# Transformer block stack: gMLP, attention, convolution branches and two SwiGLU feed-forwards

A Trainium2 kernel in raw Bass, and a series of changes to it. Each change is traced through the code, then its result is given.

The weights arrive as numbered slots: the sync engine loads each into a ring in `raw`, the scalar engine writes its rounded `hi` part into `split`, the gpsimd engine writes the remainder `lo`, and the tensor engine multiplies in three passes, `hi`·`hi`, `hi`·`lo` and `lo`·`hi`. The semaphores `hi_ready`, `lo_ready` and `slot_done` each count one per slot and order this chain, and a ring place is refilled only after the count of the slot that used it. The vector engine takes the sums out of PSUM, applies the norm factor, and keeps the residual in `xres`; it gets the squared sums for norms 1 to 5 through `sq_buf`, `sq_acc` and the tensor engine's `norm_sums`. The stages run as A slots, pair stages, a first `gate_up` and `down`, the convolution and gating slots from `S_CD`, and a second `gate_up` and `down`. Further semaphores such as `lin_ready`, `cd_used` and `dn_used` free PSUM banks and hand data between engines.

## The inputs

The reference program's inputs, by name, type and shape:

~~~text
x: float32 [1, 512, 1024]
ab_norm_g: float32 [1, 1024]
ab_w_in: float32 [1, 1024, 5632]
sgu_norm_g: float32 [1, 512]
sgu_norm_b: float32 [1, 512]
sgu_w: float32 [1, 4, 128, 128]
sgu_bias: float32 [1, 4, 128]
q_norm_g: float32 [1, 3, 64]
k_norm_g: float32 [1, 3, 64]
ab_w_out: float32 [1, 1024, 1024]
cd_norm_g: float32 [1, 1024]
cd_w_in: float32 [1, 1024, 2560]
conv_c_w: float32 [1, 31, 512]
conv_c_b: float32 [1, 512]
c_ln_g: float32 [1, 512]
c_ln_b: float32 [1, 512]
conv_d_w: float32 [1, 3, 512]
cd_w_out: float32 [1, 1024, 1024]
ffn_norm_g: float32 [2, 1024]
ffn_w_gate: float32 [2, 1024, 2816]
ffn_w_up: float32 [2, 1024, 2816]
ffn_w_down: float32 [2, 2816, 1024]
~~~

## The kernel

This version passes the check below. Parts that the changes do not touch are left out, as marked.

~~~python
from contextlib import ExitStack
import concourse.bass as bass
from concourse import mybir
F32 = mybir.dt.float32
F32R = mybir.dt.float32r
I32 = mybir.dt.int32
ALU = mybir.AluOpType
ACT = mybir.ActivationFunctionType
P = 128
T = 512
D = 1024
KD = D // P
FF = 2816
NF = FF // P
TB = T // P
HALF = NF // 2
PAIRS = 4
NB_SLOTS = 9
A_SLOTS = 8
AB_SLOTS = A_SLOTS + NB_SLOTS * PAIRS + NB_SLOTS
GU_SLOTS = 2 * NF
DN_SLOTS = 2 * KD
CD_SLOTS = 20
CDO_SLOTS = 8
C_TAPS = 31
D_TAPS = 3
KEYS = T + 2 * P
EPS = 1e-6
MAGIC = 1597463007.0
BIG = 3.0e38
S_PAIR = A_SLOTS
S_FFN0 = AB_SLOTS
S_DN0 = S_FFN0 + GU_SLOTS
S_CD = S_DN0 + DN_SLOTS
S_FFN1 = S_CD + CD_SLOTS + CDO_SLOTS
S_DN1 = S_FFN1 + GU_SLOTS
V_QK = 0
V_AB, V_F0, V_CD, V_F1 = 6, 14, 22, 30
V_CW = 38
V_CB = V_CW + 4 * C_TAPS
V_LG = V_CB + 4
V_LB = V_LG + 4
V_DW = V_LB + 4
V_N = V_DW + 4 * D_TAPS
C_ID = 0
C_HM = 128
C_1024 = 130
C_512 = 131
C_AVG = 132
C_N = C_AVG + 128
MISC = 2
SC = 3
PT = 5
OB = 7
STAT, BC = 7, 6
def build(nc, x_cls, x_nat, w_ab, w_dn0, w_cd, w_dn1, vecs_d, consts_d, rows_d, sguw_d, masks_d, rope_d, out):
    with ExitStack() as ctx:
        def alloc(c, name, shape, dt=F32):
            return c.enter_context(nc.sbuf_tensor(name, shape, dt))
        def sem(name):
            return ctx.enter_context(nc.semaphore(name))
# ... lines 62 to 119 left out
        ps = ctx.enter_context(nc.psum_tensor("ps", [P, 8, T], F32))
# ... lines 121 to 148 left out
        def raw_ab(s):
            return raw[:, (s % 3) * KD * P:(s % 3 + 1) * KD * P]
        def raw_late(q, tiles):
            return raw[:, (q % 4) * HALF * P:((q % 4) * HALF + tiles) * P]
        def hi_lo_ab(s):
            o = (s % 3) * 16 * P
            return split[:, o:o + KD * P], split[:, o + KD * P:o + 2 * KD * P]
        def hi_lo_late(q, tiles):
            o = (q % 2) * 22 * P
            return split[:, o:o + tiles * P], split[:, o + tiles * P:o + 2 * tiles * P]
        def natural(ap):
            return ap.rearrange("p (i r) -> p r i", r=TB)
        def classes(ap):
            return ap.rearrange("p (r i) -> p r i", r=TB)
        block = ctx.enter_context(nc.Block())
        @block.sync
        def _(sp):
            def load(dst, src, s_):
                sp.dma_start(dst, src).then_inc(s_, 16)
            def slot(dram, index, dst, s_):
                load(dst, dram[index, :, :] if isinstance(index, int) else
                     dram[bass.ds(index, 1), :, :].rearrange("a p n -> p (a n)"), s_)
            slot(w_ab, 0, raw_ab(0), raw3[0])
            load(vecs[:], vecs_d, vecs_loaded)
            for k in range(KD):
                load(xres[:, k, :], x_cls[:, k, :], x_loaded[k])
                if k in (3, 7):
                    s = k // 4 + 1
                    slot(w_ab, s, raw_ab(s), raw3[s])
            load(consts[:], consts_d, const_loaded)
            load(sguw[:], sguw_d, a_loaded)
            load(rows[:], rows_d, a_loaded)
            load(rope[:], rope_d, rope_loaded)
            with sp.Fori(1, 6) as i:
                for b in range(3):
                    sp.wait_ge(lo_ready, 3 * i + (b - 2))
                    slot(w_ab, 3 * i + b, raw_ab(b), raw3[b])
            sp.wait_ge(xg_ready, KD)
            sp.wait_ge(sq_used, KD)
            load(xres[:], x_nat, xnat_loaded)
            sp.wait_ge(cat_l, 4)
            load(masks[:], masks_d, masks_loaded)
            with sp.Fori(6, 17) as i:
                for b in range(3):
                    sp.wait_ge(lo_ready, 3 * i + (b - 2))
                    slot(w_ab, 3 * i + b, raw_ab(b), raw3[b])
            for s in (51, 52):
                sp.wait_ge(lo_ready, s - 2)
                slot(w_ab, s, raw_ab(s), raw3[s % 3])
            def phase(dram, start, n, tiles, at, skip=0):
                with sp.Fori(skip, n // 4) as i:
                    for b in range(4):
                        sp.wait_ge(lo_ready, 4 * i + (start + b - 3))
                        slot(dram, 4 * i + (at + b), raw_late(b, tiles), raw4[b])
            sp.wait_ge(lo_ready, AB_SLOTS)
            for b in range(4):
                slot(w_ab, AB_SLOTS + b, raw_late(b, KD), raw4[b])
            phase(w_ab, S_FFN0, GU_SLOTS, KD, AB_SLOTS, skip=1)
            phase(w_dn0, S_DN0, DN_SLOTS, HALF, 0)
            phase(w_cd, S_CD, CD_SLOTS + CDO_SLOTS + GU_SLOTS, KD, 0)
            phase(w_dn1, S_DN1, DN_SLOTS, HALF, 0)
            with sp.Fori(0, KD) as n:
                sp.wait_ge(dn_used, n + (KD + 1))
                sp.dma_start(out[bass.ds(n, 1), :, :].rearrange("a p t -> p (a t)"),
                             xres[:, bass.ds(n, 1), :].rearrange("p a t -> p (a t)")).then_inc(stored, 16)
            sp.wait_ge(stored, 16 * KD)
        @block.gpsimd
        def _(pool):
            pool.wait_ge(a_loaded, 32)
            pool.affine_select(out=sguw[:], in_=sguw[:], compare_op=ALU.is_ge, fill=0.0, base=0,
                               pattern=[[0, 4], [1, P]], channel_multiplier=-1).then_inc(sguw_masked, 1)
            def lo_part(s, src, hi_lo):
                hi, lo = hi_lo
                pool.wait_ge(hi_ready, s + 1)
                pool.tensor_tensor(lo, src, hi.bitcast(F32), ALU.subtract).then_inc(lo_ready, 1)
            with pool.Fori(0, 17) as i:
                for b in range(3):
                    lo_part(3 * i + b, raw_ab(b), hi_lo_ab(b))
            for s in (51, 52):
                lo_part(s, raw_ab(s), hi_lo_ab(s))
            def lo_phase(start, n, tiles):
                with pool.Fori(0, n // 4) as i:
                    for b in range(4):
                        lo_part(4 * i + (start + b), raw_late(b, tiles), hi_lo_late(b, tiles))
            lo_phase(S_FFN0, GU_SLOTS, KD)
            lo_phase(S_DN0, DN_SLOTS, HALF)
            d = 1
            for q in range(20):
                lo_part(S_CD + q, raw_late(q, KD), hi_lo_late(q, KD))
                for _ in range(2 if q >= 3 else 0):
                    if d < C_TAPS:
                        pool.wait_ge(prod_ready, d + 1)
                        if d > 1:
                            pool.wait_ge(prod_added, d - 1)
                        pool.tensor_tensor(c_acc[:, 0, d:T], c_acc[:, 0, d:T], prods[:, d % 3, 0:T - d], ALU.add)\
                            .then_inc(prod_added, 1)
                        d += 1
            assert d == C_TAPS
            lo_phase(S_CD + 20, CDO_SLOTS + GU_SLOTS, KD)
            lo_phase(S_DN1, DN_SLOTS, HALF)
        @block.scalar
        def _(act):
            def hi_late(s, q, tiles, fills):
                act.wait_ge(raw4[q % 4], fills)
                act.wait_ge(slot_done, s - 1)
                act.activation(hi_lo_late(q, tiles)[0], raw_late(q, tiles), ACT.Copy).then_inc(hi_ready, 1)
            def x_hi(k, col):
                gain = vecs[:, col + k:col + k + 1]
                act.activation(xg_hi[:, k, :], xres[:, k, :], ACT.Identity, scale=gain).then_inc(xh_ready, 1)
            def x_square(k, h, m):
                if m >= 2:
                    act.wait_ge(sq_used, m - 1)
                act.activation(sq_buf[:, h, :], xres[:, k, :], ACT.Square).then_inc(sq_ready, 1)
            def first_hi(s):
                act.wait_ge(raw3[s], 16)
                act.activation(hi_lo_ab(s)[0], raw_ab(s), ACT.Copy).then_inc(hi_ready, 1)
            first_hi(0)
            act.wait_ge(vecs_loaded, 16)
            for k in range(KD):
                act.wait_ge(x_loaded[k], 16)
                x_hi(k, V_AB)
                if k == 4:
                    first_hi(1)
            for k in range(KD):
                x_square(k, k % 2, k)
            for j in range(A_SLOTS):
                s = j + 2
                act.wait_ge(raw3[s % 3], 16 * (s // 3 + 1))
                if s >= 3:
                    act.wait_ge(slot_done, s - 2)
                act.activation(hi_lo_ab(s)[0], raw_ab(s), ACT.Copy).then_inc(hi_ready, 1)
                act.wait_ge(a_lin, j + 1)
                dst = vg[:, j, :] if j < 4 else u[:, j - 4, :]
                act.activation(natural(dst), classes(tmp[:, j % 2, :]), ACT.Gelu).then_inc(gelu_done, 1)
            def attention_softmax(j, n):
                act.wait_ge(scores_used, n + 1)
                act.activation(prob[:], sm[:], ACT.Exp, bias=nmax[:, j % 2:j % 2 + 1], scale=-1.0,
                               accum_out=den[:, j % 2:j % 2 + 1]).then_inc(exp_done, 1)
            def probs_out(j, n):
                act.wait_ge(pt_ready, n + 1)
                if j:
                    act.wait_ge(pv_done, n)
                act.activation(prob_t[:], probsT, ACT.Copy).then_inc(pt_out, 1)
            def concat_hi(index, f_count, src):
                act.wait_ge(cat_f, f_count)
                act.activation(cat_hi[:, index, :] if isinstance(index, int) else
                               cat_hi[:, bass.ds(index, 1), :].rearrange("p a t -> p (a t)"),
                               src, ACT.Copy).then_inc(cat_h, 1)
            def pair_stage(st, attn, proj=True):
                for j in range(NB_SLOTS):
                    n = 8 * (st - 1) + j
# ... lines 300 to 304 left out
                    if not (isinstance(st, int) and s + 2 >= AB_SLOTS):
                        act.wait_ge(raw3[(j + 1) % 3], 16 * (3 * st + (S_PAIR + j + 2) // 3 + 1))
                        act.wait_ge(slot_done, s)
                        act.activation(hi_lo_ab(j + 1)[0], raw_ab(j + 1), ACT.Copy).then_inc(hi_ready, 1)
                    if proj:
                        if not attn and j == 6:
                            for g in range(4):
                                concat_hi(g, g + 1, tmp[:, g % 2, :])
                        act.wait_ge(slot_done, s + 1)
                        bank = MISC if j == 8 else j % 2
                        if j < 6:
# ... lines 316 to 322 left out
                            else:
                                act.wait_ge(sq_used, KD)
                            act.activation(sq_buf[:, j % 2, :], ps[:, bank, :], ACT.Square).then_inc(qkv_used, 1)
                        else:
                            if j == 6 and attn:
# ... lines 328 to 338 left out
                x_hi(k, V_F0)
            hi_late(S_FFN0 + 1, 1, KD, 16)
            for k in range(KD):
                x_square(k, k % 2, KD + k)
            def gate_up(s0, q0, f0, next_tiles):
                hi_late(s0 + 2, 2, KD, 16 * (q0 // 4 + 1))
                def body(i, last):
                    for h in range(2):
                        f = 2 * i + (f0 + h)
                        for e in range(2):
                            b = 2 * h + e + 3
                            tiles = next_tiles if last and b >= 4 else KD
                            hi_late(4 * i + (s0 + b), b % 4, tiles, 64 * 0 + 16 * (i + (q0 // 4 + b // 4 + 1)))
                            if e == 0:
                                act.wait_ge(lin_ready, f + 1)
                                act.activation(g_act[:, 0, :], tmp[:, 0, :], ACT.Silu).then_inc(silu_done, 1)
                                act.wait_ge(h_f, f + 1)
                                dst = h_hi[:, f - f0, :] if isinstance(i, int) else \
                                    h_hi[:, bass.ds(2 * i + h, 1), :].rearrange("p a t -> p (a t)")
                                act.activation(dst, g_act[:, 1, :], ACT.Copy).then_inc(h_h, 1)
                n = GU_SLOTS // 4
                with act.Fori(0, n - 1) as i:
                    body(i, False)
                body(n - 1, True)
            def down(s1, q1, col=None, m0=0):
                def body(i, last):
                    for b in range(3, 7):
                        tiles = HALF if b == 3 or not last else KD
                        if b == 3 or not last or col is not None:
                            hi_late(4 * i + (s1 + b), b % 4, tiles, 16 * (i + (q1 // 4 + b // 4 + 1)))
                        if col is not None and b in (3, 5):
                            n = 2 * i + (b - 3) // 2
                            act.wait_ge(dn_used, n + 1)
                            x_hi(n, col)
                            x_square(n, (b - 3) // 2, n + m0)
                        if last and b == 5:
                            break
                for i in range(DN_SLOTS // 4):
                    body(i, i == DN_SLOTS // 4 - 1)
            gate_up(S_FFN0, 0, 0, HALF)
            down(S_DN0, GU_SLOTS, V_CD, 2 * KD)
            q_cd = GU_SLOTS + DN_SLOTS
            n_cat = 0
            products = [0]
            def pool_tap():
                d = products[0]
                if d == C_TAPS:
                    return
                w = V_CW + C_TAPS - 1 - d
                if d == 0:
                    act.wait_ge(c_ready, 1)
                    act.activation(c_acc[:, 0, :], c_in[:, 0, :], ACT.Identity, scale=vecs[:, w:w + 1],
                                   bias=vecs[:, V_CB:V_CB + 1]).then_inc(prod_ready, 1)
                else:
                    if d > 3:
                        act.wait_ge(prod_added, d - 3)
                    act.activation(prods[:, d % 3, :], c_in[:, 0, :], ACT.Identity, scale=vecs[:, w:w + 1])\
                        .then_inc(prod_ready, 1)
                products[0] += 1
            for q in range(CD_SLOTS + CDO_SLOTS):
                hi_late(S_CD + q + 2, (q + 2) % 4, KD, 16 * ((q_cd + q + 2) // 4 + 1))
                if q < 8 and q % 2:
                    i = q // 2
                    act.wait_ge(cd_used, 2 * i + 2)
                    act.activation(c_sig[:, i % 2, :], c_gate[:, i % 2, :], ACT.Sigmoid).then_inc(cgate_act, 1)
                if 1 <= q < 17:
                    for _ in range(2):
                        pool_tap()
                if q >= 24:
                    for k in (2 * (q - 24), 2 * (q - 24) + 1):
                        act.wait_ge(cd_used, 28 + k + 1)
                        x_hi(k, V_F1)
                        x_square(k, k % 2, 3 * KD + 4 + k)
                if 8 <= q < 20 and (q - 8) % 3 == 2:
                    act.wait_ge(ccat_f, n_cat + 1)
                    act.activation(ccat_hi[:, 4 + n_cat, :], d_out[:, n_cat % 2, :], ACT.Copy).then_inc(ccat_h, 1)
                    n_cat += 1
                if q == 21:
                    for i in range(4):
                        act.wait_ge(xc_ready, i + 1)
                        act.wait_ge(sq_used, 3 * KD + i - 1)
                        act.activation(sq_buf[:, i % 2, :], c_acc[:, i, :], ACT.Square).then_inc(sq_ready, 1)
                if q == 22:
                    for i in range(4):
                        act.wait_ge(cn_ready, i + 1)
                        act.activation(c_in[:, i, :], c_acc[:, i, :], ACT.Silu, scale=vecs[:, V_LG + i:V_LG + i + 1],
                                       bias=vecs[:, V_LB + i:V_LB + i + 1]).then_inc(csilu_done, 1)
                        act.wait_ge(csilu_done, i + 1)
                        act.activation(ccat_hi[:, i, :], c_in[:, i, :], ACT.Copy).then_inc(ccat_h, 1)
# ... lines 428 to 431 left out
        def _(pe):
            def passes(out_, hi, lo, t, m_hi, m_lo, first, last):
                w_hi, w_lo = hi[:, t * P:(t + 1) * P], lo[:, t * P:(t + 1) * P]
                pe.matmul(out_, w_hi, m_hi, start=first, stop=False)
                pe.matmul(out_, w_hi, m_lo, start=False, stop=False)
                return pe.matmul(out_, w_lo, m_hi, start=False, stop=last)
            def project(s, hi_lo, bank, act_hi, act_lo, kts=range(KD), ready=None):
                pe.wait_ge(lo_ready, s + 1)
                for t, k in enumerate(kts):
                    if ready is not None:
                        pe.wait_ge(ready[0], ready[1] + k + 1)
                    last = passes(ps[:, bank, :], *hi_lo, t, act_hi[:, k, :], act_lo[:, k, :], t == 0,
                                  t == len(kts) - 1)
                last.then_inc(slot_done, 1)
            def norm_sums(which, mean_col):
                pe.wait_ge(sq_used, (8, 16, 24, 28, 36)[which - 1])
                for r in range(TB):
                    last = pe.matmul(ps[:, STAT, r:r + 1], sq_acc[:, r * P:(r + 1) * P],
                                     consts[:, mean_col:mean_col + 1], start=True, stop=True)
                last.then_inc(stat_ready, 1)
            def norm_spread(which):
                pe.wait_ge(rstd_tok, which)
                for r in range(TB):
                    last = pe.transpose(ps[:, BC, r * P:(r + 1) * P],
                                        rstd_t[:, r:r + 1].to_broadcast([P, P]), ident)
                last.then_inc(bc_ready, 1)
            def norm(which, mean_col=C_1024):
                norm_sums(which, mean_col)
                norm_spread(which)
            for j in range(A_SLOTS):
                if j >= 5:
                    pe.wait_ge(a_lin, j - 4)
                project(j, hi_lo_ab(j), j % 5, xg_hi, xg_lo, ready=(xg_ready, 0) if j == 0 else None)
                if j == 1:
                    pe.wait_ge(const_loaded, 16)
                    norm(1)
            def score(j, n):
                h, r = divmod(j, TB)
                rows_ = slice(64 * h, 64 * h + 64)
                cls = slice(r * P, (r + 1) * P)
                if j:
                    pe.wait_ge(scores_used, n)
                pe.matmul(scores[:, 0:T], qk_cur[rows_, 0, cls], qk_cur[rows_, 1, :], start=True, stop=True)
                pe.matmul(scores[:, T:T + P], qk_cur[rows_, 2, cls], qk_cur[rows_, 3, cls], start=True, stop=True)
                pe.matmul(scores[:, T + P:KEYS], qk_cur[rows_, 4, cls], qk_cur[rows_, 5, cls], start=True, stop=True)\
                    .then_inc(scores_ready, 1)
            def turn(n):
                pe.wait_ge(probs_ready, n + 1)
                for c in range(KEYS // P):
                    last = pe.transpose(probsT[:, c * P:(c + 1) * P], prob[:, c * P:(c + 1) * P], ident)
                last.then_inc(pt_ready, 1)
            def weigh(j, n):
                h, r = divmod(j, TB)
                pe.wait_ge(pt_out, n + 1)
                blocks = [(0, c) for c in range(TB)] + [(1, r), (2, r)]
                for c, (g, blk) in enumerate(blocks):
                    last = pe.matmul(ps[64 * h:64 * h + 64, OB, r * P:(r + 1) * P],
                                     v_cur[:, g, blk, 64 * h:64 * h + 64], prob_t[:, c * P:(c + 1) * P],
                                     start=(c == 0), stop=(c == len(blocks) - 1))
                last.then_inc(pv_done, 1)
            def misc_done_before(k):
                pe.wait_ge(misc_used, k)
            def turn_v(g, st, k):
                misc_done_before(k)
                if g == 0:
                    pe.wait_ge(qkv_used, 9 * st)
                for r in range(TB):
                    last = pe.transpose(ps[:, MISC, r * P:(r + 1) * P], v_raw[:, g, r * P:(r + 1) * P], ident)
                last.then_inc(misc_ready, 1)
            def head_sums(b, k, st):
                misc_done_before(k)
                pe.wait_ge(qkv_used, 9 * st + 2 * b + 2)
                for t in range(2):
                    for r in range(TB):
                        c = (t * TB + r) * 2
                        last = pe.matmul(ps[:, MISC, c:c + 2], sq_buf[:, t, r * P:(r + 1) * P],
                                         consts[:, C_HM:C_HM + 2], start=True, stop=True)
                last.then_inc(misc_ready, 1)
            def head_spread(b, t, k, st):
                misc_done_before(k)
                pe.wait_ge(rq_ready, 3 * st + b + 1)
                for r in range(TB):
                    c = (t * TB + r) * 2
                    last = pe.transpose(ps[:, MISC, r * P:(r + 1) * P],
                                        wide[:, c * 64:(c + 2) * 64], ident)
                last.then_inc(misc_ready, 1)
            def pair_stage(st, attn, proj=True):
                base = misc_base(st, attn)
                nv = 3 if attn else 0
                for j in range(NB_SLOTS):
# ... lines 522 to 534 left out
                    if proj:
# ... lines 536 to 546 left out
                        else:
                            pe.wait_ge(a_lin, 6 + j)
                        project(s, hi_lo_ab(S_PAIR + j), MISC if j == 8 else j % 2, xg_hi, xg_lo)
                    if not proj and j < 8:
# ... lines 551 to 556 left out
                    if proj and not attn and j == 0:
                        pe.wait_ge(gelu_done, 4)
                        pe.wait_ge(a_lin, A_SLOTS)
                        for c in range(TB):
                            for g in range(4):
# ... lines 562 to 569 left out
                    if proj and not attn and j == 5:
                        pe.wait_ge(ln_ready, 4)
                        pe.wait_ge(sguw_masked, 1)
                        for g in range(4):
                            for c in range(TB):
# ... lines 575 to 577 left out
                    if attn and j >= 1:
                        if j == 1:
                            pe.wait_ge(misc_used, base + 3)
                            pe.wait_ge(cat_f, 3 + st)
                        weigh(j - 1, n - 1)
# ... lines 583 to 590 left out
            for n in range(KD):
                pe.wait_ge(out_used, max(KD, 6 + n))
                last = passes(ps[:, n % 3, :], hi, lo, n, cat_hi[:, KD - 1, :], cat_lo[:, KD - 1, :], True, True)
                last.then_inc(out_ready if n < KD - 1 else slot_done, 1)
            def gate_up(s0, q0, f0, which):
                def body(i, first):
                    for b in range(4):
                        if not first:
                            pe.wait_ge(up_used if b % 2 else lin_ready, 2 * i + (f0 + b // 2 - 1))
                        elif b == 0:
                            pe.wait_ge(*((out_used, 2 * KD) if which == 2 else (cd_used, CD_SLOTS + 2 * CDO_SLOTS)))
                        project(4 * i + (s0 + b), hi_lo_late(b, KD), b, xg_hi, xg_lo,
                                ready=(xg_ready, xg_base[which]) if first and b == 0 else None)
                        if first and b == 1:
                            norm(norm_index[which])
                body(0, True)
                with pe.Fori(1, GU_SLOTS // 4) as i:
                    body(i, False)
            xg_base = {2: KD, 3: 2 * KD, 4: 3 * KD}
            norm_index = {2: 2, 3: 3, 4: 5}
            def down(s1, f0, n0):
                def body(i, first):
                    for b in range(4):
                        bank = 4 + b // 2
                        hi, lo = hi_lo_late(b, HALF)
                        s_ = 4 * i + (s1 + b)
                        pe.wait_ge(lo_ready, s_ + 1)
                        if not first and b % 2 == 0:
                            pe.wait_ge(dn_used, 2 * i + (n0 + b // 2 - 1))
                        for t in range(HALF):
                            k = (b % 2) * HALF + t
                            if first and b < 2:
                                pe.wait_ge(h_ready, f0 + k + 1)
                            last = passes(ps[:, bank, :], hi, lo, t, h_hi[:, k, :], h_lo[:, k, :], k == 0,
                                          k == NF - 1)
                        last.then_inc(slot_done, 1)
                body(0, True)
                with pe.Fori(1, DN_SLOTS // 4) as i:
                    body(i, False)
            gate_up(S_FFN0, 0, 0, 2)
            down(S_DN0, 0, 0)
            e = 0
            pe.wait_ge(dn_used, KD)
            for q in range(CD_SLOTS):
                if e >= 6:
                    pe.wait_ge(cd_used, e - 5)
                project(S_CD + q, hi_lo_late(q, KD), e % 6, xg_hi, xg_lo, ready=(xg_ready, 2 * KD) if q == 0 else None)
                e += 1
                if q == 1:
                    norm(3)
            def out_slot(m, half):
                nonlocal e
                q = CD_SLOTS + m
                hi, lo = hi_lo_late(q, KD)
                pe.wait_ge(lo_ready, S_CD + q + 1)
                for n in range(2):
                    pe.wait_ge(cd_used, e - 5)
                    for t in range(4):
                        last = passes(ps[:, e % 6, :], hi, lo, 4 * n + t, ccat_hi[:, 4 * half + t, :],
                                      ccat_lo[:, 4 * half + t, :], t == 0, t == 3)
                    if n == 0:
                        last.then_inc(cdo_ready, 1)
                    e += 1
                last.then_inc(slot_done, 1)
            def channel_mean():
                pe.wait_ge(conv, 3 * C_TAPS)
                pe.wait_ge(prod_added, C_TAPS - 1)
                for i in range(4):
                    last = pe.matmul(ps[:, BC, :], consts[:, C_AVG:C_AVG + P], c_acc[:, i, :], start=(i == 0),
                                     stop=(i == 3))
                last.then_inc(mean_ready, 1)
# ... lines 662 to 675 left out
        def _(v):
            order = [0, 0]
            def link(ins, fence=True):
                order[1] += 1
                ins.then_inc(dve, 1)
                if fence:
                    v.wait_ge(dve, order[0] + order[1])
            def gate():
                link(v.memset(gate_cell[:], 0.0), fence=False)
            def rsqrt(n):
                m, y, t, h = (z[:, 0:n] for z in (st_m, st_y, st_t, st_h))
                link(v.tensor_scalar(t.bitcast(I32), m.bitcast(I32), 1, None, ALU.logical_shift_right), fence=False)
                link(v.tensor_scalar(h, m, -0.5, None, ALU.mult))
                link(v.tensor_scalar(y.bitcast(I32), t.bitcast(I32), -1.0, MAGIC, ALU.mult, ALU.add))
                for _ in range(3):
                    link(v.tensor_tensor(t, y, y, ALU.mult))
                    link(v.tensor_tensor(t, t, h, ALU.mult))
                    link(v.scalar_tensor_tensor(out=y, in0=t, scalar=1.5, in1=y, op0=ALU.add, op1=ALU.mult))
            def x_lo(k, col, count):
                gain = vecs[:, col + k:col + k + 1]
                v.wait_ge(xh_ready, count)
                v.scalar_tensor_tensor(out=xg_lo[:, k, :], in0=xres[:, k, :], scalar=gain,
                                       in1=xg_hi[:, k, :].bitcast(F32), op0=ALU.mult, op1=ALU.subtract)\
                    .then_inc(xg_ready, 1)
            def norm_finish(which, spread=True):
                v.wait_ge(stat_ready, which)
                link(v.tensor_scalar(st_m[:, 0:TB], ps[:, STAT, 0:TB], EPS, None, ALU.add))
                rsqrt(TB)
                v.tensor_copy(rstd_t[:], st_y[:, 0:TB]).then_inc(rstd_tok, 1)
                if spread:
                    v.wait_ge(bc_ready, which)
                    v.tensor_copy(rstd_b[:], ps[:, BC, :]).then_inc(rstd_ready, 1)
                    v.wait_ge(rstd_ready, rstd_count[which])
            rstd_count = {1: 1, 2: 2, 3: 3, 5: 4}
            def add_square(h, m, restart=False):
                v.wait_ge(sq_ready, m + 1)
                if restart:
                    v.tensor_copy(sq_acc[:], sq_buf[:, h, :]).then_inc(sq_used, 1)
                else:
                    v.wait_ge(sq_used, m)
                    v.tensor_tensor(sq_acc[:], sq_acc[:], sq_buf[:, h, :], ALU.add).then_inc(sq_used, 1)
            def scaled(dst, bank):
                return v.tensor_tensor(dst, ps[:, bank, :], rstd_b[:], ALU.mult)
            v.wait_ge(vecs_loaded, 16)
# ... lines 720 to 725 left out
            for j in range(A_SLOTS):
                v.wait_ge(slot_done, j + 1)
                if j >= 2:
                    v.wait_ge(gelu_done, j - 1)
                scaled(tmp[:, j % 2, :], j % 5).then_inc(a_lin, 1)
            def scores_to_softmax(j, n):
                v.wait_ge(masks_loaded, 16)
                v.wait_ge(scores_ready, n + 1)
                gate()
                v.tensor_tensor_reduce(out=sm[:], in0=scores, in1=masks[:, j % TB, :], scale=-0.125, scalar=BIG,
                                       op0=ALU.add, op1=ALU.min, accum_out=nmax[:, j % 2:j % 2 + 1])\
                    .then_inc(scores_used, 1)
            def normalise(j, n):
                v.wait_ge(exp_done, n + 1)
                link(v.reciprocal(rden[:, j % 2:j % 2 + 1], den[:, j % 2:j % 2 + 1]))
                v.tensor_scalar(prob[:], prob[:], rden[:, j % 2:j % 2 + 1], None, ALU.mult).then_inc(probs_ready, 1)
            def v_out(g, k):
                v.wait_ge(misc_ready, k + 1)
                v.tensor_tensor(v_cur[:, g, :, :], ps[:, MISC, :].rearrange("p (r c) -> p r c", r=TB),
                                rstd_t[:, :].unsqueeze(2).to_broadcast([P, TB, P]), ALU.mult).then_inc(misc_used, 1)
            def head_factors(b, k):
                v.wait_ge(misc_ready, k + 1)
# ... lines 748 to 764 left out
            def head_scale(b, t, k):
                tile_ = 2 * b + t
                v.wait_ge(misc_ready, k + 1)
                v.scalar_tensor_tensor(out=qk_next[:, tile_, :], in0=qk_next[:, tile_, :],
                                       scalar=vecs[:, V_QK + tile_:V_QK + tile_ + 1], in1=ps[:, MISC, :],
                                       op0=ALU.mult, op1=ALU.mult).then_inc(misc_used, 1)
                v.wait_ge(misc_used, k + 1)
# ... lines 772 to 832 left out
            def gmlp_norm():
# ... lines 834 to 847 left out
                for c in range(TB):
                    v.tensor_tensor(vg[:, c, :], vg[:, c, :], rows[:, 1, :], ALU.add).then_inc(ln_ready, 1)
            def gmlp_gate():
                for g in range(4):
# ... lines 852 to 856 left out
                    link(v.tensor_tensor(dst.rearrange("p (c t) -> p c t", c=TB),
                                         ps[:, SC + g, :].rearrange("p (c t) -> p c t", c=TB), bias, ALU.add))
                    v.tensor_tensor(dst, dst, u[:, g, :], ALU.mult).then_inc(cat_f, 1)
                    if g >= 1:
                        gmlp_lo(g - 1)
                gmlp_lo(3)
            def gmlp_lo(g):
                v.wait_ge(cat_h, g + 1)
                v.tensor_tensor(cat_lo[:, g, :], tmp[:, g % 2, :], cat_hi[:, g, :].bitcast(F32), ALU.subtract)\
                    .then_inc(cat_l, 1)
# ... lines 867 to 876 left out
            for n in range(KD):
                v.wait_ge(*((out_ready, n + 1) if n < KD - 1 else (slot_done, AB_SLOTS)))
                v.tensor_tensor(xres[:, n, :], xres[:, n, :], ps[:, n % 3, :], ALU.add).then_inc(out_used, 1)
                if n >= 1:
                    x_lo(n - 1, V_F0, KD + n)
# ... lines 882 to 884 left out
            def gate_up(s0, f0):
                with v.Fori(0, NF // 2) as i:
                    for h in range(2):
                        f = 2 * i + (f0 + h)
                        v.wait_ge(slot_done, 4 * i + (s0 + 2 * h + 1))
                        scaled(tmp[:, 0, :], 2 * h).then_inc(lin_ready, 1)
                        v.wait_ge(slot_done, 4 * i + (s0 + 2 * h + 2))
                        scaled(tmp[:, 1, :], 2 * h + 1).then_inc(up_used, 1)
                        v.wait_ge(up_used, f + 1)
                        v.wait_ge(silu_done, f + 1)
                        v.tensor_tensor(g_act[:, 1, :], g_act[:, 0, :], tmp[:, 1, :], ALU.mult).then_inc(h_f, 1)
                        v.wait_ge(h_h, f + 1)
                        hi, lo = (z[:, bass.ds(2 * i + h, 1), :].rearrange("p a t -> p (a t)") for z in (h_hi, h_lo))
                        v.tensor_tensor(lo, g_act[:, 1, :], hi.bitcast(F32), ALU.subtract).then_inc(h_ready, 1)
            def down(s1, n0, col=None, m0=0):
                for n in range(KD):
                    v.wait_ge(slot_done, s1 + 2 * n + 2)
                    v.tensor_tensor(xres[:, n, :], xres[:, n, :], ps[:, 4 + n % 2, :], ALU.add).then_inc(dn_used, 1)
                    if col is not None:
                        x_lo(n, col, m0 + n + 1)
                        add_square(n % 2, m0 + n, restart=(n == 0))
            norm_finish(2)
            gate_up(S_FFN0, 0)
            down(S_DN0, 0, V_CD, 2 * KD)
            norm_finish(3)
            steps = {i: [] for i in range(1, 4)}
            def conv_steps(count, ready):
                while count:
                    open_ = [i for i in range(1, ready) if len(steps[i]) < C_TAPS]
                    if not open_:
# ... lines 915 to 929 left out
            for i in range(4):
                v.wait_ge(slot_done, S_CD + 2 * i + 1)
                scaled(tmp[:, i % 2, :], (2 * i) % 6).then_inc(cd_used, 1)
                v.wait_ge(slot_done, S_CD + 2 * i + 2)
                if i >= 2:
                    v.wait_ge(cgate_act, i - 1)
                scaled(c_gate[:, i % 2, :], (2 * i + 1) % 6).then_inc(cd_used, 1)
                v.wait_ge(cgate_act, i + 1)
                v.tensor_tensor(c_in[:, i, :], tmp[:, i % 2, :], c_sig[:, i % 2, :], ALU.mult).then_inc(c_ready, 1)
                v.wait_ge(c_ready, i + 1)
                conv_steps(CONV_EARLY if i >= 1 else 0, i + 1)
            for i in range(4):
                b = 8 + 3 * i
                v.wait_ge(slot_done, S_CD + b + 1)
                scaled(tmp[:, 0, :], b % 6).then_inc(cd_used, 1)
                conv_steps(CONV_STEP, 4)
                v.wait_ge(slot_done, S_CD + b + 2)
                scaled(tmp[:, 1, :], (b + 1) % 6).then_inc(cd_used, 1)
                v.wait_ge(cd_used, b + 2)
                y, z = d_y[:, i % 2, :], d_z[:, i % 2, :]
                link(v.tensor_tensor(y, tmp[:, 0, :], tmp[:, 1, :], ALU.mult))
# ... lines 951 to 955 left out
                conv_steps(CONV_STEP, 4)
                v.wait_ge(slot_done, S_CD + b + 3)
                scaled(tmp[:, 0, :], (b + 2) % 6).then_inc(cd_used, 1)
                v.wait_ge(cd_used, b + 3)
                v.tensor_tensor(d_out[:, i % 2, :], z, tmp[:, 0, :], ALU.mult).then_inc(ccat_f, 1)
                conv_steps(CONV_STEP, 4)
                v.wait_ge(ccat_h, i + 1)
                v.tensor_tensor(ccat_lo[:, 4 + i, :], d_out[:, i % 2, :], ccat_hi[:, 4 + i, :].bitcast(F32),
                                ALU.subtract).then_inc(ccat_l, 1)
            e = CD_SLOTS
            def add_out(m):
                nonlocal e
                for n in range(2):
                    if n == 0:
                        v.wait_ge(cdo_ready, m + 1)
                    else:
                        v.wait_ge(slot_done, S_CD + CD_SLOTS + m + 1)
                    t = 2 * (m % 4) + n
                    v.tensor_tensor(xres[:, t, :], xres[:, t, :], ps[:, e % 6, :], ALU.add).then_inc(cd_used, 1)
                    e += 1
            conv_steps(3 * C_TAPS, 4)
# ... lines 977 to 979 left out
            for i in range(4):
                v.tensor_tensor(c_acc[:, i, :], c_acc[:, i, :], ps[:, BC, :], ALU.subtract).then_inc(xc_ready, 1)
            for i in range(4):
                add_square(i % 2, 3 * KD + i, restart=(i == 0))
            add_out(2)
            norm_finish(4, spread=False)
            add_out(3)
            v.wait_ge(bc_ready, 4)
            for i in range(4):
                v.tensor_tensor(c_acc[:, i, :], c_acc[:, i, :], ps[:, BC, :], ALU.mult).then_inc(cn_ready, 1)
            for i in range(4):
                v.wait_ge(ccat_h, 4 + i + 1)
                v.tensor_tensor(ccat_lo[:, i, :], c_in[:, i, :], ccat_hi[:, i, :].bitcast(F32), ALU.subtract)\
                    .then_inc(ccat_l, 1)
            for m in range(4, 8):
                v.wait_ge(cd_used, e - 6)
                add_out(m)
                for k in (2 * m - 8, 2 * m - 7):
                    x_lo(k, V_F1, 3 * KD + k + 1)
                for k in (2 * m - 8, 2 * m - 7):
                    add_square(k % 2, 3 * KD + 4 + k, restart=(k == 0))
            norm_finish(5)
            gate_up(S_FFN1, NF)
            down(S_DN1, KD)
LOOP_STEPS = 8 * 2 + 3 * (2 + 12 + 5)
CONV_EARLY = 10
CONV_STEP = 6
def misc_base(st, attn):
    return 9 + 12 * (st - 1) if attn else 0
def misc_ssq(st, b, attn):
    return misc_base(st, attn) + (3 if attn else 0) + 3 * b + 1
def _tiles(w, cols, rows):
    import numpy as np
    return np.concatenate([w[k * 128:(k + 1) * 128, c:c + 128] for k, c in zip(rows, cols)], axis=1)
def kernel(**inputs):
# ... lines 1015 to 1021 left out
    def slot(w, c, ks=k8):
        return _tiles(w, [c] * len(ks), ks)
# ... lines 1024 to 1035 left out
    def gate_up(layer):
        r = []
        for t in range(NF):
            r += [slot(a["ffn_w_gate"][layer], 128 * t), slot(a["ffn_w_up"][layer], 128 * t)]
        return r
    def down(layer):
        w = a["ffn_w_down"][layer]
        return np.stack([slot(w, 128 * n, list(range(HALF * h, HALF * h + HALF))) for n in range(8) for h in range(2)])
# ... lines 1044 to 1057 left out
    def cols(vec):
        return vec.reshape(-1, 128).T
# ... lines 1060 to 1063 left out
    def taps(w):
        return w.T.reshape(4, 128, w.shape[0]).transpose(1, 0, 2).reshape(128, -1)
# ... lines 1066 to 1100 left out
    for name in arrays:
        arrays[name] = np.ascontiguousarray(arrays[name])
        args.append(nc.dram_tensor(name, arrays[name].shape, _mybir.dt.float32, kind="ExternalInput").ap())
    out = nc.dram_tensor("out", [KD, 128, T], _mybir.dt.float32, kind="ExternalOutput").ap()
# ... lines 1105 to 1109 left out
~~~

## The check

Each version is built for the chip and then run in the instruction-level simulator with its race detector on. The run must end, and the outputs must be finite and agree with the reference within bounds. A version can fail by a data race (a PSUM bank conflict among them), a semaphore race, a deadlock, NaN or inf, wrong values, a read of memory that it has not written, or a refusal by the build. The simulator fills memory that was never written with NaN and refuses most reads of bytes that still belong to an earlier tile.

## Change 1, to the kernel above

~~~diff
--- before.py
+++ after.py
@@ -345,13 +345,13 @@
                 def body(i, last):
                     for h in range(2):
                         f = 2 * i + (f0 + h)
+                        act.wait_ge(lin_ready, f + 1)
+                        act.activation(g_act[:, 0, :], tmp[:, 0, :], ACT.Silu).then_inc(silu_done, 1)
                         for e in range(2):
                             b = 2 * h + e + 3
                             tiles = next_tiles if last and b >= 4 else KD
                             hi_late(4 * i + (s0 + b), b % 4, tiles, 64 * 0 + 16 * (i + (q0 // 4 + b // 4 + 1)))
                             if e == 0:
-                                act.wait_ge(lin_ready, f + 1)
-                                act.activation(g_act[:, 0, :], tmp[:, 0, :], ACT.Silu).then_inc(silu_done, 1)
                                 act.wait_ge(h_f, f + 1)
                                 dst = h_hi[:, f - f0, :] if isinstance(i, int) else \
                                     h_hi[:, bass.ds(2 * i + h, 1), :].rearrange("p a t -> p (a t)")
@@ -396,11 +396,11 @@
                         .then_inc(prod_ready, 1)
                 products[0] += 1
             for q in range(CD_SLOTS + CDO_SLOTS):
-                hi_late(S_CD + q + 2, (q + 2) % 4, KD, 16 * ((q_cd + q + 2) // 4 + 1))
                 if q < 8 and q % 2:
                     i = q // 2
                     act.wait_ge(cd_used, 2 * i + 2)
                     act.activation(c_sig[:, i % 2, :], c_gate[:, i % 2, :], ACT.Sigmoid).then_inc(cgate_act, 1)
+                hi_late(S_CD + q + 2, (q + 2) % 4, KD, 16 * ((q_cd + q + 2) // 4 + 1))
                 if 1 <= q < 17:
                     for _ in range(2):
                         pool_tap()
@@ -462,7 +462,7 @@
                 if j >= 5:
                     pe.wait_ge(a_lin, j - 4)
                 project(j, hi_lo_ab(j), j % 5, xg_hi, xg_lo, ready=(xg_ready, 0) if j == 0 else None)
-                if j == 1:
+                if j == 2:
                     pe.wait_ge(const_loaded, 16)
                     norm(1)
             def score(j, n):
@@ -601,7 +601,7 @@
                             pe.wait_ge(*((out_used, 2 * KD) if which == 2 else (cd_used, CD_SLOTS + 2 * CDO_SLOTS)))
                         project(4 * i + (s0 + b), hi_lo_late(b, KD), b, xg_hi, xg_lo,
                                 ready=(xg_ready, xg_base[which]) if first and b == 0 else None)
-                        if first and b == 1:
+                        if first and b == 2:
                             norm(norm_index[which])
                 body(0, True)
                 with pe.Fori(1, GU_SLOTS // 4) as i:
@@ -636,7 +636,7 @@
                     pe.wait_ge(cd_used, e - 5)
                 project(S_CD + q, hi_lo_late(q, KD), e % 6, xg_hi, xg_lo, ready=(xg_ready, 2 * KD) if q == 0 else None)
                 e += 1
-                if q == 1:
+                if q == 3:
                     norm(3)
             def out_slot(m, half):
                 nonlocal e
~~~

In the scalar block the change issues the Silu of `gate_up` and the Sigmoid of the `q` loop ahead of the `hi_late` beside each, and the tensor block runs `norm(1)`, the `gate_up` norm and `norm(3)` after later projections. Two things are to be checked: whether `lin_ready` can reach `f + 1` without the `hi_late` now behind it, and whether `cd_used` can reach `2 * i + 2` likewise.

`hi_late(s0 + 2, 2, KD, ...)` stands in front of the `gate_up` loop. With f counted from 0 in the layer, the step for f splits slots `s0 + 2f + 3` and `s0 + 2f + 4`, so slots up to `s0 + 2f + 2` are split when its Silu waits. `lin_ready` for f needs slot `s0 + 2f` projected and the norm finished, and the norm, now after b = 2, needs slot `s0 + 2`. This wait can be met.

`S_CD` is 113. The last `down` body splits slots 113 and 114, and q = 0 splits 115. At q = 1 the Sigmoid waits for `cd_used` at 2, with the `hi_late` of slot 116 behind it.

Every `cd_used` increment follows `norm_finish(3)`, which waits for `stat_ready` at 3. The tensor engine raises that in `norm(3)`, now behind the projection of slot 116, which waits for `lo_ready` at 117. Its `lo_part` waits for `hi_ready` at 117, and only the `hi_late` behind the Sigmoid raises that. Scalar, vector, tensor and gpsimd wait in a ring, and none can move.

Verdict: it deadlocks.

Result: the version deadlocked.

~~~text
DeadlockException: Deadlock detected!
simulate(): machine quiescent with 55 timeline(s) still parked — deadlock:
  core 0 I-1222: parked on SemWait { wait: SyncWait { sync_type: semaphore, id: 163, ant_name: Some("cd_used"), wait_mode: sem_ge_imm, wait_value: Some(2), wait_reg: None }, receive_overhead_ns: 8 }
  core 0 I-1224: parked on DeviceAcquire { device: Engine { engine: Activation, component: WAIT_STAGE }, role: OTHER, parts: DeviceParts { mask: 65535, mode: 0 } }
  core 0 I-3724: parked on DeviceAcquire { device: Engine { engine: PE, component: WAIT_STAGE }, role: OTHER, parts: DeviceParts { mask: 65535, mode: 0 } }
  core 0 I-3724: parked on SemWait { wait: SyncWait { sync_type: semaphore, id: 122, ant_name: Some("lo_ready"), wait_mode: sem_ge_imm, wait_value: Some(117), wait_reg: None }, receive_overhead_ns: 29 }
[cut]
~~~

## Change 2, to the kernel above

This one passes the check and is taken as given; a later change starts from it.

~~~diff
--- before.py
+++ after.py
@@ -252,13 +252,17 @@
                 act.wait_ge(raw4[q % 4], fills)
                 act.wait_ge(slot_done, s - 1)
                 act.activation(hi_lo_late(q, tiles)[0], raw_late(q, tiles), ACT.Copy).then_inc(hi_ready, 1)
+            def dyn(z, k):
+                if isinstance(k, int):
+                    return z[:, k, :]
+                return z[:, bass.ds(k, 1), :].rearrange("p a t -> p (a t)")
             def x_hi(k, col):
-                gain = vecs[:, col + k:col + k + 1]
-                act.activation(xg_hi[:, k, :], xres[:, k, :], ACT.Identity, scale=gain).then_inc(xh_ready, 1)
+                gain = vecs[:, col + k:col + k + 1] if isinstance(k, int) else vecs[:, bass.ds(k + col, 1)]
+                act.activation(dyn(xg_hi, k), dyn(xres, k), ACT.Identity, scale=gain).then_inc(xh_ready, 1)
             def x_square(k, h, m):
-                if m >= 2:
+                if not isinstance(m, int) or m >= 2:
                     act.wait_ge(sq_used, m - 1)
-                act.activation(sq_buf[:, h, :], xres[:, k, :], ACT.Square).then_inc(sq_ready, 1)
+                act.activation(sq_buf[:, h, :], dyn(xres, k), ACT.Square).then_inc(sq_ready, 1)
             def first_hi(s):
                 act.wait_ge(raw3[s], 16)
                 act.activation(hi_lo_ab(s)[0], raw_ab(s), ACT.Copy).then_inc(hi_ready, 1)
~~~

## Change 3, on top of change 2

~~~diff
--- before.py
+++ after.py
@@ -349,13 +349,13 @@
                 def body(i, last):
                     for h in range(2):
                         f = 2 * i + (f0 + h)
+                        act.wait_ge(lin_ready, f + 1)
+                        act.activation(g_act[:, 0, :], tmp[:, 0, :], ACT.Silu).then_inc(silu_done, 1)
                         for e in range(2):
                             b = 2 * h + e + 3
                             tiles = next_tiles if last and b >= 4 else KD
                             hi_late(4 * i + (s0 + b), b % 4, tiles, 64 * 0 + 16 * (i + (q0 // 4 + b // 4 + 1)))
                             if e == 0:
-                                act.wait_ge(lin_ready, f + 1)
-                                act.activation(g_act[:, 0, :], tmp[:, 0, :], ACT.Silu).then_inc(silu_done, 1)
                                 act.wait_ge(h_f, f + 1)
                                 dst = h_hi[:, f - f0, :] if isinstance(i, int) else \
                                     h_hi[:, bass.ds(2 * i + h, 1), :].rearrange("p a t -> p (a t)")
@@ -377,8 +377,9 @@
                             x_square(n, (b - 3) // 2, n + m0)
                         if last and b == 5:
                             break
-                for i in range(DN_SLOTS // 4):
-                    body(i, i == DN_SLOTS // 4 - 1)
+                with act.Fori(0, DN_SLOTS // 4 - 1) as i:
+                    body(i, False)
+                body(DN_SLOTS // 4 - 1, True)
             gate_up(S_FFN0, 0, 0, HALF)
             down(S_DN0, GU_SLOTS, V_CD, 2 * KD)
             q_cd = GU_SLOTS + DN_SLOTS
@@ -400,11 +401,11 @@
                         .then_inc(prod_ready, 1)
                 products[0] += 1
             for q in range(CD_SLOTS + CDO_SLOTS):
-                hi_late(S_CD + q + 2, (q + 2) % 4, KD, 16 * ((q_cd + q + 2) // 4 + 1))
                 if q < 8 and q % 2:
                     i = q // 2
                     act.wait_ge(cd_used, 2 * i + 2)
                     act.activation(c_sig[:, i % 2, :], c_gate[:, i % 2, :], ACT.Sigmoid).then_inc(cgate_act, 1)
+                hi_late(S_CD + q + 2, (q + 2) % 4, KD, 16 * ((q_cd + q + 2) // 4 + 1))
                 if 1 <= q < 17:
                     for _ in range(2):
                         pool_tap()
@@ -466,7 +467,7 @@
                 if j >= 5:
                     pe.wait_ge(a_lin, j - 4)
                 project(j, hi_lo_ab(j), j % 5, xg_hi, xg_lo, ready=(xg_ready, 0) if j == 0 else None)
-                if j == 1:
+                if j == 2:
                     pe.wait_ge(const_loaded, 16)
                     norm(1)
             def score(j, n):
@@ -605,7 +606,7 @@
                             pe.wait_ge(*((out_used, 2 * KD) if which == 2 else (cd_used, CD_SLOTS + 2 * CDO_SLOTS)))
                         project(4 * i + (s0 + b), hi_lo_late(b, KD), b, xg_hi, xg_lo,
                                 ready=(xg_ready, xg_base[which]) if first and b == 0 else None)
-                        if first and b == 1:
+                        if first and b == 2:
                             norm(norm_index[which])
                 body(0, True)
                 with pe.Fori(1, GU_SLOTS // 4) as i:
@@ -640,7 +641,7 @@
                     pe.wait_ge(cd_used, e - 5)
                 project(S_CD + q, hi_lo_late(q, KD), e % 6, xg_hi, xg_lo, ready=(xg_ready, 2 * KD) if q == 0 else None)
                 e += 1
-                if q == 1:
+                if q == 3:
                     norm(3)
             def out_slot(m, half):
                 nonlocal e
@@ -695,11 +696,15 @@
                     link(v.tensor_tensor(t, y, y, ALU.mult))
                     link(v.tensor_tensor(t, t, h, ALU.mult))
                     link(v.scalar_tensor_tensor(out=y, in0=t, scalar=1.5, in1=y, op0=ALU.add, op1=ALU.mult))
+            def dyn(z, k):
+                if isinstance(k, int):
+                    return z[:, k, :]
+                return z[:, bass.ds(k, 1), :].rearrange("p a t -> p (a t)")
             def x_lo(k, col, count):
-                gain = vecs[:, col + k:col + k + 1]
+                gain = vecs[:, col + k:col + k + 1] if isinstance(k, int) else vecs[:, bass.ds(k + col, 1)]
                 v.wait_ge(xh_ready, count)
-                v.scalar_tensor_tensor(out=xg_lo[:, k, :], in0=xres[:, k, :], scalar=gain,
-                                       in1=xg_hi[:, k, :].bitcast(F32), op0=ALU.mult, op1=ALU.subtract)\
+                v.scalar_tensor_tensor(out=dyn(xg_lo, k), in0=dyn(xres, k), scalar=gain,
+                                       in1=dyn(xg_hi, k).bitcast(F32), op0=ALU.mult, op1=ALU.subtract)\
                     .then_inc(xg_ready, 1)
             def norm_finish(which, spread=True):
                 v.wait_ge(stat_ready, which)
@@ -901,12 +906,16 @@
                         hi, lo = (z[:, bass.ds(2 * i + h, 1), :].rearrange("p a t -> p (a t)") for z in (h_hi, h_lo))
                         v.tensor_tensor(lo, g_act[:, 1, :], hi.bitcast(F32), ALU.subtract).then_inc(h_ready, 1)
             def down(s1, n0, col=None, m0=0):
-                for n in range(KD):
-                    v.wait_ge(slot_done, s1 + 2 * n + 2)
-                    v.tensor_tensor(xres[:, n, :], xres[:, n, :], ps[:, 4 + n % 2, :], ALU.add).then_inc(dn_used, 1)
-                    if col is not None:
-                        x_lo(n, col, m0 + n + 1)
-                        add_square(n % 2, m0 + n, restart=(n == 0))
+                if col is not None:
+                    link(v.memset(sq_acc[:], 0.0))
+                with v.Fori(0, KD // 2) as i:
+                    for h in range(2):
+                        v.wait_ge(slot_done, 4 * i + (s1 + 2 * h + 2))
+                        x_ = dyn(xres, 2 * i + h)
+                        v.tensor_tensor(x_, x_, ps[:, 4 + h, :], ALU.add).then_inc(dn_used, 1)
+                        if col is not None:
+                            x_lo(2 * i + h, col, 2 * i + (m0 + h + 1))
+                            add_square(h, 2 * i + (m0 + h))
             norm_finish(2)
             gate_up(S_FFN0, 0)
             down(S_DN0, 0, V_CD, 2 * KD)
@@ -996,7 +1005,7 @@
                 v.tensor_tensor(ccat_lo[:, i, :], c_in[:, i, :], ccat_hi[:, i, :].bitcast(F32), ALU.subtract)\
                     .then_inc(ccat_l, 1)
             for m in range(4, 8):
-                v.wait_ge(cd_used, e - 6)
+                v.wait_ge(cd_used, e - 7)
                 add_out(m)
                 for k in (2 * m - 8, 2 * m - 7):
                     x_lo(k, V_F1, 3 * KD + k + 1)
~~~

The change rolls both `down` bodies into `Fori` loops with `sq_acc` zeroed first, moves Silu and Sigmoid ahead of `hi_late`, moves three `norm` calls later and loosens a `cd_used` wait to `e - 7`. Two things are to be checked: whether the Sigmoid's `cd_used` wait can be met before the `hi_late` behind it runs, and whether each `add_out` reads `xres` tiles whose earlier writes are ordered before it.

`S_CD` is 113. The last pass of the scalar `down` body, still outside the new loop, splits slots 113 and 114, and q = 0 splits 115. At q = 1 the scalar engine waits for `cd_used` at 2 before the `hi_late` of slot 116. The first `cd_used` increment is a vector `scaled`, behind `norm_finish(3)` and its wait for `stat_ready` at 3. That count comes from `norm(3)`, which under `if q == 3:` follows the projection of slot 116. The projection waits for `lo_ready` at 117, `lo_part` waits for `hi_ready` at 117, and the 117th `hi_ready` is the `hi_late` held behind the Sigmoid. The ring is closed with `cd_used` at 0.

`add_out(m)` for m from 4 has e = 20 + 2m, and its two tiles were last written with `cd_used` increments 13 + 2m and 14 + 2m. The wait `e - 7` covers only the first. `cdo_ready`, however, is raised after `out_slot` itself waits for `e - 5`, which is 15 + 2m. Both writes are ordered, but the kernel deadlocks before reaching them.

Verdict: it deadlocks.

Result: the version deadlocked.

~~~text
DeadlockException: Deadlock detected!
simulate(): machine quiescent with 55 timeline(s) still parked — deadlock:
  core 0 I-1245: parked on SemWait { wait: SyncWait { sync_type: semaphore, id: 163, ant_name: Some("cd_used"), wait_mode: sem_ge_imm, wait_value: Some(2), wait_reg: None }, receive_overhead_ns: 8 }
  core 0 I-1247: parked on DeviceAcquire { device: Engine { engine: Activation, component: WAIT_STAGE }, role: OTHER, parts: DeviceParts { mask: 65535, mode: 0 } }
  core 0 I-3748: parked on DeviceAcquire { device: Engine { engine: PE, component: WAIT_STAGE }, role: OTHER, parts: DeviceParts { mask: 65535, mode: 0 } }
  core 0 I-3748: parked on SemWait { wait: SyncWait { sync_type: semaphore, id: 122, ant_name: Some("lo_ready"), wait_mode: sem_ge_imm, wait_value: Some(117), wait_reg: None }, receive_overhead_ns: 29 }
[cut]
~~~

## Change 4, to the kernel above

~~~diff
--- before.py
+++ after.py
@@ -214,14 +214,16 @@
             sp.wait_ge(stored, 16 * KD)
         @block.gpsimd
         def _(pool):
-            pool.wait_ge(a_loaded, 32)
-            pool.affine_select(out=sguw[:], in_=sguw[:], compare_op=ALU.is_ge, fill=0.0, base=0,
-                               pattern=[[0, 4], [1, P]], channel_multiplier=-1).then_inc(sguw_masked, 1)
             def lo_part(s, src, hi_lo):
                 hi, lo = hi_lo
                 pool.wait_ge(hi_ready, s + 1)
                 pool.tensor_tensor(lo, src, hi.bitcast(F32), ALU.subtract).then_inc(lo_ready, 1)
-            with pool.Fori(0, 17) as i:
+            for s in range(3):
+                lo_part(s, raw_ab(s), hi_lo_ab(s))
+            pool.wait_ge(a_loaded, 32)
+            pool.affine_select(out=sguw[:], in_=sguw[:], compare_op=ALU.is_ge, fill=0.0, base=0,
+                               pattern=[[0, 4], [1, P]], channel_multiplier=-1).then_inc(sguw_masked, 1)
+            with pool.Fori(1, 17) as i:
                 for b in range(3):
                     lo_part(3 * i + b, raw_ab(b), hi_lo_ab(b))
             for s in (51, 52):
@@ -271,6 +273,10 @@
                     first_hi(1)
             for k in range(KD):
                 x_square(k, k % 2, k)
+            def gelu(j):
+                act.wait_ge(a_lin, j + 1)
+                dst = vg[:, j, :] if j < 4 else u[:, j - 4, :]
+                act.activation(natural(dst), classes(tmp[:, j % 2, :]), ACT.Gelu).then_inc(gelu_done, 1)
             for j in range(A_SLOTS):
                 s = j + 2
                 act.wait_ge(raw3[s % 3], 16 * (s // 3 + 1))
~~~

The change has the gpsimd block run `lo_part` for slots 0 to 2 before the `affine_select` on `sguw`, starts its loop at 1, and defines a scalar helper `gelu`. Two things are to be checked: whether each slot still raises `lo_ready` exactly once and in order, and whether the wait on `a_loaded` and the raising of `sguw_masked` can complete in their later place without blocking another engine.

Each `lo_part` adds one to `lo_ready` after waiting for `hi_ready` at s + 1. The unrolled calls take slots 0, 1 and 2, `pool.Fori(1, 17)` takes 16 × 3 slots from 3 to 50, and the closing pair takes 51 and 52. That makes 53 increments in slot order, equal to `AB_SLOTS`. `affine_select` touches only `sguw`, and `gelu` gains no call, so it emits nothing.

`a_loaded` at 32 is two DMAs of 16, for `sguw` and `rows`. The sync block issues both before its first `wait_ge`, so no engine holds them back. Ahead of that wait gpsimd now needs `hi_ready` at 3: `first_hi(0)`, `first_hi(1)` and the copy at j = 0, which has s = 2 and skips the `slot_done` wait. The tensor engine's wait for `sguw_masked` stands at `j == 5` of a pair stage, behind all eight `A_SLOTS` projections, so no step towards that third count needs the mask. The reader of `sguw` still waits for the mask, which itself follows the full DMA count. Both waits end.

Verdict: it passes the check.

Result: the version passed the check.

## Change 5, to the kernel above

~~~diff
--- before.py
+++ after.py
@@ -401,6 +401,7 @@
                     i = q // 2
                     act.wait_ge(cd_used, 2 * i + 2)
                     act.activation(c_sig[:, i % 2, :], c_gate[:, i % 2, :], ACT.Sigmoid).then_inc(cgate_act, 1)
+                hi_late(S_CD + q + 2, (q + 2) % 4, KD, 16 * ((q_cd + q + 2) // 4 + 1))
                 if 1 <= q < 17:
                     for _ in range(2):
                         pool_tap()
~~~

The change adds, after the Sigmoid step of the scalar block's `q` loop, a `hi_late` call with the same arguments as the one that opens each iteration. Two things are to be checked: whether `hi_ready` still counts one per slot, as the `s + 1` wait in `lo_part` assumes, and whether every write of `hi_lo_late` and read of `raw_late` is ordered against the other engines' accesses.

`lo_part` for slot s waits for `hi_ready` at s + 1, which allows one increment per slot. `S_CD` is 113. At q = 0, slots 0 to 114 have given 115, and the first `hi_late` of slot 115 gives 116. The Sigmoid branch is skipped, and the second call gives 117 for the same slot. That would release `lo_part` for slot 116 against a `hi` half not yet written, a fault that would harm a chip.

It needs the second call to finish, and that call already collides. Both calls write `hi_lo_late(2, KD)[0]`, columns 0 to 1023 of `split`. Normally the writers of one half are slots s - 2 and s, and `act.wait_ge(slot_done, s - 1)` proves slot s - 2 consumed. Here both calls wait for 114, which proves slot 113 finished and says nothing of the first write for slot 115. The `raw4` wait is equally met.

No semaphore wait orders the second write after the first, so the check reports a data race. Two equal writes alone would not harm a chip; the extra count would.

Verdict: it fails with a data race.

Result: the version failed with a data race.

~~~text
RaceCondition: Single-core race (core 0)
WRITE(split) without proper synchronization with prior op WRITE(split) which is Activation instruction #348, but this WRITE is only synchronized with Activation instructions through #346.
Prior Instruction I-1220 : ACT Activation wait:S[slot_done]>=114 out=[dt.float32r@split_set:[[6144, 128], [1, 1024]]] in=[dt.float32@raw_set+2816:[[5632, 128], [1, 1024]], 0, 1, 0] func=ActivationFunctionType.Copy  update:S[hi_ready]++1
Current Instruction I-1223 : ACT Activation wait:S[slot_done]>=114 out=[dt.float32r@split_set:[[6144, 128], [1, 1024]]] in=[dt.float32@raw_set+2816:[[5632, 128], [1, 1024]], 0, 1, 0] func=ActivationFunctionType.Copy  update:S[hi_ready]++1
~~~
